# A change to a kernel

A Trainium2 kernel in raw Bass. Each change is traced through the code before it is run; then its result is given, and at the end why.

## The inputs

From the reference program:

~~~python
D_MODEL = 1024
BATCH = 1
SEQ = 512
DEPTH = 1
CTX_LEN = 256
GRID_W = 64
EXPAND = 2
D_INNER = EXPAND * D_MODEL
D_FOURIER = D_INNER // 4
FOURIER_GROUP = 64
N_FOURIER_GROUPS = D_FOURIER // FOURIER_GROUP
D_SSD = D_INNER - D_FOURIER
SSD_HEAD_DIM = 64
N_SSD_HEADS = D_SSD // SSD_HEAD_DIM
N_BC_GROUPS = 4
HEADS_PER_GROUP = N_SSD_HEADS // N_BC_GROUPS
D_STATE = 128
CONV_K = 3
CONV_CH = D_SSD + 2 * N_BC_GROUPS * D_STATE
CHUNK = 128
D_PROJ = 2 * D_FOURIER + D_SSD + CONV_CH + 2 * N_SSD_HEADS
PROJ_SPLITS = (D_FOURIER, 2 * D_FOURIER, 2 * D_FOURIER + D_SSD, 2 * D_FOURIER + D_SSD + CONV_CH)
EPS = 1e-6
DEPTH_2 = 2
HEAD_DIM = 64
HG_HEADS = 4
HG_WIDTH = HG_HEADS * HEAD_DIM
HG_CHUNK = 64
ATT_HEADS = 8
ATT_KV_HEADS = 2
ATT_WIDTH = ATT_HEADS * HEAD_DIM
ATT_KV_WIDTH = ATT_KV_HEADS * HEAD_DIM
WINDOW = 128
ROPE_THETA = 10000.0
SG_GROUPS = 4
SG_WIDTH = SG_GROUPS * HEAD_DIM
SG_CHUNK = 128
MIX_WIDTH = HG_WIDTH + ATT_WIDTH + SG_WIDTH
D_FF = 2816
N_NORMS = 8
def setup_inputs(seed=0):
    out = dict(first_inputs(seed))
    for name, value in second_inputs(seed + 1).items():
        if name != "x":
            out[name + "_2"] = value
    return out
def setup_inputs(seed=0):
    import zlib
    import numpy as np
    out = dict(_drawn_inputs(seed))
    spreads = {}
    factors = {'ctx': 8.0,
     'c_ctx': 8.0,
     'conv_b': 4.689,
     'd_skip': 4.04,
     'ssd_norm_w': 2.971,
     'b_fourier': 24.215,
     'attn_sinks_2': 8.0,
     'sg_ln_gain_2': 3.16,
     'hgrn_norm_gain_2': 3.584}
    for name, (base, spread) in spreads.items():
        noise = np.random.default_rng([zlib.crc32(name.encode()), seed]).standard_normal(out[name].shape)
        drawn = base * np.exp(spread * noise) if base else spread * noise
        out[name] = __import__('jax').numpy.asarray(drawn.astype(out[name].dtype))
    for name, factor in factors.items():
        out[name] = (out[name] * factor).astype(out[name].dtype)
    return out
~~~

## The kernel

This version passes the check below. Parts that the changes do not touch are left out, as marked.

~~~python
from contextlib import ExitStack
import numpy as np
import concourse.bass as bass
from concourse import mybir
F32 = mybir.dt.float32
F32R = mybir.dt.float32r
I32 = mybir.dt.int32
U8 = mybir.dt.uint8
ALU = mybir.AluOpType
ACT = mybir.ActivationFunctionType
AX = mybir.AxisListType
P = 128
SEQ = 512
CTX = 256
HALF = SEQ // 2
D = 1024
KT = D // P
EPS = 1e-6
SLOTS = 3
ADA_SLOTS = 7
ADA_SPLIT = 4
TURNED = 7
# ... lines 23 to 26 left out
UNIT = 8
# ... lines 28 to 44 left out
ADA_T = 3 * KT
# ... lines 46 to 49 left out
DT0, B0, XS0, C0, U0, ZF0, IN1A_T = 0, 1, 5, 17, 21, 25, 29
# ... lines 51 to 62 left out
WHOLE_UNITS = ADA_T * KT // UNIT
ADA_UNITS = WHOLE_UNITS * 2 // 3
ADA_WHOLE = (3, 5, 7, 9, 11, 13)
ADA_SLOT = {0: 0, 1: 1, 2: 2, 4: 3, 6: 0, 8: 1, 10: 2, 12: 3, 14: 2, 15: 3}
# ... lines 67 to 76 left out
    bank, earlier, last, ring = [], [], {}, 0
# ... lines 78 to 103 left out
    def done(self, name, *keys, bank_of=None):
        s = self.sem(name)
        self.n[name] += 1
        for key in keys:
            assert (name, key) not in self.values, (name, key)
            self.values[name, key] = self.n[name]
        if bank_of is not None:
            self.freed[bank_of] = (name, self.n[name])
        return s, 1
    def after(self, name, key):
        if self.counted is None:
            return self.sem(name), 1
        return self.sem(name), self.counted[0][name, key]
# ... lines 117 to 122 left out
C_ID, C_ONE, C_BLK, C_ROT, C_TRI, C_BELOW = range(0, 6 * P, P)
# ... lines 124 to 161 left out
P1_NORM, P1_ADA, P1_CONV, P1_CB, P1_SSD, P1_BF = 0, 8, 32, 32 + 180, 32 + 180 + 20, 32 + 180 + 32
P1_FIN, P1_C, P1_D, P1_DTB = P1_BF + 4, P1_BF + 12, P1_BF + 28, P1_BF + 52
P1_COLS = P1_DTB + 2
def build(nc, a, out, counted, stages):
    first_block, first_tile, units = stream_plan(stages)
    acc_of, earlier = accumulators(stages)
    ctx = ExitStack()
    with ctx:
        ev = Events(nc, ctx, counted)
        done, after, bank_free = ev.done, ev.after, ev.bank_free
        base = -(-nc.sbuf_base // 32) * 32
        def at(name, offset, shape, dt=F32):
            return nc.alloc_sbuf_tensor_at(name, [P, *shape], dt, offset=base + offset)
        def loads(*names):
            return {n: ctx.enter_context(nc.semaphore(f"loaded_{n}")) for n in names}
        KB = 1024
# ... lines 178 to 184 left out
        CONST = 96 * KB
        DYN = CONST + 15 * KB
        table = at("table", CONST, [C_COLS])
        masks = at("masks", CONST + 5 * KB, [len(LEVELS) + 1, P], U8)
        below = at("below", CONST + 4128, [P], U8)
        dt_tok = at("dt_tok", CONST + 4256, [4, HEADS])
        ident2 = at("ident2", CONST + 4640, [64], F32R)
        pairs = at("pairs", CONST + 13 * KB + 1536, [64], F32R)
        masks_f = at("masks_f", DYN + 28 * KB, [len(LEVELS) + 1, P])
        par2 = at("par2", CONST + 6 * KB, [DEPTH, P2_COLS])
        lower = at("lower", CONST + 6 * KB + 640, [DEPTH, 2, 2])
        small = at("small", CONST + 6 * KB + 704, [80])
        cos_t = at("cos_t", CONST + 7 * KB, [SEQ])
        sin_t = at("sin_t", CONST + 9 * KB, [SEQ])
        inv_rms = at("inv_rms", CONST + 11 * KB, [SEQ])
        sq_sum = at("sq_sum", CONST + 13 * KB, [SEQ])
        tmp = [at(f"tmp{i}", DYN + 88 * KB + 2 * KB * i, [SEQ]) for i in range(3)]
        SM = DYN + 94 * KB
# ... lines 203 to 246 left out
        cum = at("cum", CONST + 7 * KB, [SEQ + CTX])
        dft_c = at("dft_c", CONST + 10 * KB, [2 * P])
        tot_diag = at("tot_diag", CONST + 11 * KB, [4, DT_ROWS])
# ... lines 250 to 267 left out
        bias_rows = at("bias_rows", CONST + 13 * KB, [DT_ROWS // 16, P], F32R)
        bias_pieces = at("bias_pieces", DYN + 86 * KB, [DT_ROWS // 16, P])
        states = at("states", CONST + 7 * KB, [2, GC])
        y_part = at("y_part", CONST + 10 * KB, [2, GC])
        mix_hi2 = at("mix_hi2", DYN, [MIX_T - KT, SEQ], F32R)
        mix_lo2 = at("mix_lo2", DYN + 16 * KB, [MIX_T - KT, SEQ], F32R)
        par1 = at("par1", SM, [P1_COLS])
        mod = at("mod", SM + 1216, [ADA_T, 2])
# ... lines 276 to 278 left out
        ctx_w_tok = at("ctx_w_tok", SM + 2240, [2, DT_ROWS])
        dt_small = at("dt_small", SM + 2624, [8])
        ada_raw = [at(f"ada_raw{i}", o, [UNIT, P]) for i, o in
                   enumerate((36 * KB, 40 * KB, 44 * KB, DYN + 72 * KB, DYN + 76 * KB, DYN + 36 * KB, DYN + 88 * KB))]
# ... lines 283 to 290 stand in the diff
        ctx_total = at("ctx_total", DYN + 27 * KB, [CTX])
        ple_raw = at("ple_raw", DYN + 16 * KB, [PLE_T, SEQ])
        ple_hi = at("ple_hi", DYN + 20 * KB, [PLE_T, SEQ], F32R)
        ple_lo = at("ple_lo", DYN + 24 * KB, [PLE_T, SEQ], F32R)
        diagonal = [at(f"diagonal{i}", DYN + 92 * KB + KB * i, [2, P]) for i in range(2)]
        ident = table[:, C_ID:C_ID + P]
        ones = table[:, C_ONE:C_ONE + P]
        blk64 = table[:, C_BLK:C_BLK + P]
        rot = table[:, C_ROT:C_ROT + P]
        banks = ctx.enter_context(nc.psum_tensor("banks", [P, 8, SEQ], F32))
        bank = [banks[:, i] for i in range(8)]
        acc = bank
        norm_bank = bank[4]
        mix_bank = bank[5:]
        rot_bank = [bank[i] for i in (2, 7, 4, 7, 6)]
# ... lines 306 to 312 stand in the diff
        unit_split = ctx.enter_context(nc.semaphore("unit_split"))
        ld = loads("par1", "ctx", "dft_c", "dft_t", "x_again", "table", "masks", "par2", "pos", "h", *[f"mix{i}" for i in range(DEPTH)],
                   *[f"ple{i}" for i in range(DEPTH)])
        stored = ctx.enter_context(nc.semaphore("stored"))
        block = ctx.enter_context(nc.Block())
        def ada_loaded(u):
            return ada_landed[u % ADA_SLOTS], 16 * (u // ADA_SLOTS + 1)
        def unit_loaded(u):
            return raw_loaded[u % SLOTS], 16 * ((u - WHOLE_UNITS) // SLOTS + 1)
        split_units = units - WHOLE_UNITS
# ... lines 323 to 327 left out
        def _(sp):
            for u in range(WHOLE_UNITS):
                if u in (12, 16):
# ... lines 331 to 337 stand in the diff
                    sp.wait_ge(unit_split, r * SLOTS + (i + 1 - SLOTS))
                    sp.dma_start(raw[:, i], a["stream"][r * SLOTS + (WHOLE_UNITS + i)]).then_inc(raw_loaded[i], 16)
            for k in range(0, KT, 2):
                sp.wait_ge(*after("h_new", ("last", k + 1)))
                sp.dma_start(out[:, k:k + 2], h[:, k:k + 2]).then_inc(stored, 16)
            sp.wait_ge(stored, 16 * (KT // 2))
        @block.gpsimd
        def _(pool):
            unit_high = ev.sem("unit_high")
            split = [WHOLE_UNITS]
# ... lines 348 to 351 left out
            def low_parts(upto):
                while split[0] < upto:
                    u = split[0]
                    pool.wait_ge(unit_high, u + 1 - WHOLE_UNITS)
                    low_part(u % SLOTS).then_inc(unit_split, 1)
                    split[0] += 1
            def own_terms(g):
                pool.wait_ge(*after("cb_diag", ("x_own", g)))
                pool.tensor_tensor(y_tok[g][:, :, :].rearrange("p i (h f) -> p i h f", f=64),
                                   x_tok[:, :, g * GC:(g + 1) * GC].rearrange("p i (h f) -> p i h f", f=64),
                                   dt_tok[:, :, 6 * g:6 * g + 6].unsqueeze(3).broadcast_to([P, 4, 6, 64]), ALU.mult)\
# ... lines 363 to 375 left out
            for v in range(-6, HEADS):
                g, j = divmod(v + 6, 6)
                if g < GROUPS:
# ... lines 379 to 382 left out
                    elif j <= 4:
# ... lines 384 to 388 left out
            def low_rounds(upto):
                low_parts(min(upto, split[0] + (WHOLE_UNITS - split[0]) % SLOTS))
                begin, end = (split[0] - WHOLE_UNITS) // SLOTS, (upto - WHOLE_UNITS) // SLOTS
                if begin < end:
# ... lines 393 to 396 left out
                    split[0] = WHOLE_UNITS + end * SLOTS
                low_parts(upto)
            low_parts(WHOLE_UNITS + SLOTS * -(-(units_at("out1", 0) + 1 - WHOLE_UNITS) // SLOTS))
# ... lines 400 to 406 left out
        def units_to(q):
            layer, n = q
            return first_block[(("gu", layer, 0), ("in2", layer), ("gu", layer, 1), ("gate", layer))[n]] // UNIT
        @block.scalar
        def _(act):
            cast, last_copy = [WHOLE_UNITS], []
            def high_parts(upto):
                while cast[0] < min(upto, units):
                    u = cast[0]
                    act.wait_ge(*unit_loaded(u))
                    if u >= WHOLE_UNITS + SLOTS:
                        act.wait_ge(*after("product", ("unit", u - SLOTS)))
                    act.activation(whi[:, u % SLOTS], raw[:, u % SLOTS], ACT.Copy)\
                        .then_inc(*done("unit_high", ("unit", u)))
                    cast[0] += 1
            def tile_ready(stage, m, k):
                used = (first_block[stage] + (m + 1) * k) // UNIT
                high_parts(used + SLOTS - 1)
                act.wait_ge(*after("product", (stage, m)))
# ... lines 426 to 437 left out
            def inverse_halves(key):
                for e in range(2):
                    dst = inv_rms[:, e * HALF:e * HALF + HALF]
                    act.wait_ge(*after("summed", (key, e)))
                    act.activation(dst, bank[4 + e][:, 0:HALF], ACT.Ln, scale=1.0 / D, bias=eps).then_inc(*done("log", (key, e)))
# ... lines 443 to 466 left out
            def inverse_root(*sums):
                for key, n, src, dst in sums:
                    act.wait_ge(*after("summed", key))
# ... lines 470 to 523 left out
            def attention_masks(layer):
                act.activation(ident_r[:], ident, ACT.Copy)
                act.activation(mask_r[:], table[:, C_AMASK:C_AMASK + 2 * P], ACT.Copy, scale=1.0 / SCALE)\
                    .then_inc(*done("att_exp", (layer, "mask")))
            def attention(layer):
# ... lines 529 to 550 left out
                for i in range(16 + 2):
# ... lines 552 to 558 left out
                    elif i in (2, 3):
                        gating_high(layer, i - 2)
                    elif i in (7, 10):
# ... lines 562 to 580 left out
            def first_block_act():
                act.dma_start(par1[:, :], a["par1"]).then_inc(ld["par1"], 16)
                act.dma_start(h[:, :, :], a["x"].rearrange("p (k t) -> p k t", t=SEQ)).then_inc(ld["h"], 16)
# ... lines 584 to 590 stand in the diff
                log_and_exp()
                def ada_high(u):
                    act.wait_ge(*ada_loaded(u))
                    if u in ADA_BEFORE:
                        act.wait_ge(*after("product", ("unit", ADA_BEFORE[u])))
# ... lines 596 to 607 stand in the diff
                        act.wait_ge(*after("start_step", ("x_normed", k // 4)))
                    act.activation(x_scaled[:, k], x_scaled[:, k], ACT.Identity, bias=mod[:, k, 0:1], scale=in_scale[:, k, 0:1])\
                        .then_inc(*done("in_high", ("x_in", k)))
# ... lines 611 to 624 left out
                inverse_root(("x", D, norm_bank[:], norm_bank[:]))
                ada_high(6)
                inverse_root(("ctx", D, mix_bank[0][:, 0:CTX], mix_bank[0][:, 0:CTX]))
                ada_high(8)
                rows_out(0)
                ada_high(10)
                rows_out(1)
                rows_out(2)
                high_parts(WHOLE_UNITS + 1)
# ... lines 634 to 639 left out
                rows_out(3)
                modulated(2)
                modulated(3)
                high_parts(WHOLE_UNITS + 2)
# ... lines 644 to 654 stand in the diff
                    tile_ready("in1a", m, KT)
                    t = first_tile["in1a"] + m
                    if m == DT0:
                        act.activation(dt_raw[:, 0:SEQ], acc[acc_of[t]][:], ACT.Identity, bias=par1[:, P1_DTB:P1_DTB + 1])\
                            .then_inc(*done("dt_raw", 0, bank_of=t))
                        act.activation(dt_raw[:, SEQ:], ctx_bank[0][:, 0:CTX], ACT.Identity,
                                       bias=par1[:, P1_DTB:P1_DTB + 1]).then_inc(*done("dt_raw", 1))
                    elif U0 <= m < ZF0:
                        act.activation(u_in[:, m - U0], acc[acc_of[t]][:], ACT.Copy).then_inc(*done("u", m - U0, bank_of=t))
                    elif m >= ZF0:
                        act.activation(zf[:, m - ZF0], acc[acc_of[t]][:], ACT.Silu).then_inc(*done("zf", m - ZF0, bank_of=t))
                    if B0 + 1 <= m <= U0:
                        conv_out(m - 1)
                    if B0 + 2 <= m:
                        conv_tokens(m - 2)
                    if m == U0:
                        act.wait_ge(*after("conv_out", C0 + 3))
                        act.dma_start(dft_t[:, :, :], a["dft_t"].rearrange("p (i t) -> p i t", t=SEQ)).then_inc(ld["dft_t"], 16)
                    if m == U0 + 1:
# ... lines 674 to 690 left out
                for n in range(2 * GROUPS):
                    g, d = divmod(n, 2)
# ... lines 693 to 697 left out
                for v in range(-6, HEADS):
                    g, j = divmod(v + 6, 6)
# ... lines 700 to 713 left out
                    if g < GROUPS and j % 2:
                        m = 3 * g + j // 2
                        t = first_tile["in1b"] + m
                        act.wait_ge(*after("product", ("in1b", m)))
# ... lines 718 to 720 left out
                    if v == 0:
                        act.wait_ge(*after("dt_step", ("dt_rows", 0)))
                        act.dma_start(pos[:].bitcast(I32), a["positions"].broadcast_to([P, SEQ])).then_inc(ld["pos"], 16)
# ... lines 724 to 737 left out
                    if v >= 0 and v % 6 == 0:
                        act.wait_ge(*after("zs", v // 2 + 2))
                        act.activation(zs[:, v // 2:v // 2 + 3], zs[:, v // 2:v // 2 + 3], ACT.Silu).then_inc(*done("zs_silu", v // 6))
# ... lines 741 to 752 left out
                for m in range(KT):
                    if m < OUT1_LEADS:
                        high_parts(first_block["out1"] // UNIT + OUT1_LEADS * MIX_T // UNIT + SLOTS - 1)
                        act.wait_ge(*after("product", ("out1", m)))
# ... lines 757 to 764 left out
            def conv_out(m):
# ... lines 766 to 768 left out
                if m >= C0:
                    act.activation(c_x[:, n], buf[:, 0:SEQ], ACT.Silu, bias=b).then_inc(*done("conv_out", m))
                elif m < XS0:
                    act.activation(b_x[:, n], buf[:, 0:SEQ], ACT.Silu, bias=b)
                    act.activation(buf[:, SEQ:], buf[:, SEQ:], ACT.Silu, bias=b).then_inc(*done("conv_out", m))
                else:
                    act.activation(buf[:, :], buf[:, :], ACT.Silu, bias=b).then_inc(*done("conv_out", m))
            def conv_tokens(m):
# ... lines 777 to 785 left out
                act.activation(dst, mix_bank[2][:, 0:CTX].rearrange("p (i f) -> p i f", f=P), ACT.Copy)\
                    .then_inc(*done("conv_tok", m))
# ... lines 788 to 808 left out
            def mix1_high_part(t):
                act.wait_ge(*after("mix1", t))
                if t == 0:
                    act.wait_ge(*after("product", ("in1b", ST - 1)))
# ... lines 813 to 856 left out
            for layer in range(DEPTH):
                for s in range(4):
# ... lines 859 to 866 left out
                    if s in (0, 2):
                        gu = ("gu", layer, s // 2)
                        for j in range(FT):
                            tile_ready(gu, 2 * j + 1, KT)
                            act.wait_ge(*after("gate_scaled", (q, j)))
                            act.activation(tmp[0][:], tmp[0][:], ACT.Silu).then_inc(*done("silu", (q, j)))
# ... lines 873 to 911 left out
                            tile_ready(("gate", layer), m, KT)
# ... lines 913 to 928 left out
        def _(v):
# ... lines 930 to 1017 left out
            def hgrn_level(layer, n):
# ... lines 1019 to 1025 left out
                d, qs, ks = halves(diff[:, :, :]), halves(z[:, 0:2]), halves(key_k[:, :, :])
# ... lines 1027 to 1084 left out
            def attention(layer):
# ... lines 1086 to 1099 left out
                def probabilities(i):
# ... lines 1101 to 1106 left out
                    v.tensor_tensor(diagonal[i % 2][:, :, :], ident.unsqueeze(1).broadcast_to([P, 2, P]),
                                    st[:, 6].unsqueeze(2).broadcast_to([P, 2, P]), ALU.mult).then_inc(*done("att_scaled", (layer, i)))
# ... lines 1109 to 1138 left out
            def gating_out(layer):
                for g in range(2):
                    v.wait_ge(*after("sg_pe", ("sg_mixed", (layer, g))))
                    bias = mixpar[:, M2_SGB + g * P:M2_SGB + (g + 1) * P].unsqueeze(1).broadcast_to([P, 4, P])
# ... lines 1143 to 1148 left out
            def prepare():
# ... lines 1150 to 1166 left out
                v.tensor_tensor(small[:, 8:12].rearrange("p (l g) -> p l g", l=2), small[:, 8:12].rearrange("p (l g) -> p l g", l=2),
                                small[:, 6:8].unsqueeze(1).broadcast_to([P, 2, 2]), ALU.mult).then_inc(*done("prepared", "probs"))
# ... lines 1169 to 1213 left out
            def first_block_dve():
                v.wait_ge(*after("c_silu", "high"))
                v.tensor_tensor(c_parts[:, :, 2:4], c_silu[:, :, :], c_parts[:, :, 0:2].bitcast(F32), ALU.subtract)\
                    .then_inc(*done("start_step", ("c_low", 0)))
                def ada_low(u):
                    v.wait_ge(*after("ada_high", u))
                    if u in ADA_BEFORE:
                        v.wait_ge(*after("product", ("unit", ADA_BEFORE[u])))
                    v.tensor_tensor(ada_lo[:, ADA_SLOT[u]], ada_raw[u % ADA_SLOTS][:, :, :], ada_hi[:, ADA_SLOT[u]].bitcast(F32),
                                    ALU.subtract).then_inc(*done("ada_low", u))
# ... lines 1224 to 1226 left out
                def normed(key, dst, src, inverse):
                    n, t = src.shape[1:]
                    v.tensor_tensor(dst, src, inverse.unsqueeze(1).broadcast_to([P, n, t]), ALU.mult)\
                        .then_inc(*done("start_step", ("x_normed", key)))
                def modulation_half(e):
                    new, scales, k = slice(0, 12) if e == 0 else slice(12, 16), slice(8 + 4 * e, 12 + 4 * e), slice(4 * e, 4 * e + 4)
                    n = new.stop - new.start
                    v.wait_ge(*after("mod_turned", e))
                    v.tensor_tensor(mod[:, new], bank[TURNED][:, 2 * new.start:2 * new.stop].rearrange("p (m c) -> p m c", c=2),
                                    par1[:, P1_ADA + new.start:P1_ADA + new.stop].unsqueeze(2).broadcast_to([P, n, 2]), ALU.add)\
                        .then_inc(*done("start_step", ("mod", e)))
                    v.wait_ge(*after("start_step", ("mod", e)))
                    v.scalar_tensor_tensor(in_scale[:, k], mod[:, scales], 1.0,
# ... lines 1240 to 1245 stand in the diff
                def in_low(k):
                    for c, (src, hi, lo) in enumerate(((x_scaled, xhi, xlo), (ctx_scaled, ctx_hi, ctx_lo))):
                        v.wait_ge(*after("in_high", (k, c)))
                        v.tensor_tensor(lo[:, k], src[:, k], hi[:, k].bitcast(F32), ALU.subtract).then_inc(*done("in_low", (k, c)))
                ada_low(0)
                ada_low(1)
                for e in range(2):
                    squares_added(("x", e), x_total[e][:], x_sq[:, 4 * e:4 * e + 4])
                ada_low(2)
                squares_added("ctx", ctx_total[:], ctx_sq[:, :, :])
                v.wait_ge(ld["table"], 16)
                v.tensor_tensor(join[0:4], ident[0:4, 0:2], ident[0:4, 2:4], ALU.add).then_inc(*done("start_step", ("c_low", "join")))
                ada_low(4)
                ada_low(6)
                v.wait_ge(*after("inverse", "x"))
                normed(0, x_scaled[:, 0:4], h[:, 0:4], norm_bank[:])
                ada_low(8)
                ada_low(10)
# ... lines 1264 to 1268 left out
                ada_low(12)
                ada_low(14)
                ctx_modulated(0)
                ada_low(15)
# ... lines 1273 to 1278 left out
                for k in range(4, KT):
                    in_low(k - 2)
                    ctx_modulated(k)
                in_low(KT - 2)
# ... lines 1283 to 1297 stand in the diff
                wave_form(2)
                wave_low(0)
                wave_low(1)
                wave_form(3)
# ... lines 1302 to 1304 left out
                for n in range(2 * GROUPS):
                    g, d = divmod(n, 2)
                    if n >= 2:
                        v.wait_ge(*after("state", n - 2))
                    v.tensor_tensor(ctx_weighted[n % 2][:, :, :].rearrange("p i (h f) -> p i h f", f=64),
                                    ctx_tok[:, :, g * GC:(g + 1) * GC].rearrange("p i (h f) -> p i h f", f=64),
                                    ctx_w_tok[:, :, d * HEADS + 6 * g:d * HEADS + 6 * g + 6].unsqueeze(3)
                                    .broadcast_to([P, 2, 6, 64]), ALU.mult).then_inc(*done("ctx_weighted", n))
                for m in range(FT4):
                    t = first_tile["four"] + m
                    v.wait_ge(*after("product", ("four", m)))
                    v.scalar_tensor_tensor(zf[:, m], acc[acc_of[t]][:], par1[:, P1_BF + m:P1_BF + m + 1], zf[:, m],
# ... lines 1317 to 1321 left out
                for s in range(-6, HEADS):
                    g, j = divmod(s + 6, 6)
# ... lines 1324 to 1349 left out
                for m in range(KT):
                    t = first_tile["out1"] + m
                    v.wait_ge(*after("product", ("out1", m)))
                    v.scalar_tensor_tensor(h[:, m], acc[acc_of[t]][:], mod[:, 2 * KT + m, 0:1], h[:, m], ALU.mult, ALU.add)\
# ... lines 1354 to 1359 left out
            def convolve(m):
                t = first_tile["in1a"] + m
                w = par1[:, P1_CONV + 9 * (m - B0):P1_CONV + 9 * (m - B0) + 9]
                buf = conv[m % 2]
                v.wait_ge(*after("product", ("in1a", m)))
                if m >= B0 + 2:
                    v.wait_ge(*after("conv_out" if m - 2 >= C0 else "conv_turned", m - 2))
# ... lines 1367 to 1370 left out
                for tap in (0, 1, 2, 3, 5, 6, 7, 8):
# ... lines 1372 to 1375 left out
                    v.scalar_tensor_tensor(dst[:, ys, xs_], src[:, yi, xi], w[:, tap:tap + 1], dst[:, ys, xs_],
                                           ALU.mult, ALU.add)\
                        .then_inc(*(done("conv", m, bank_of=t) if tap == 8 and m >= C0 else
                                    done("conv_tap", (m, tap), bank_of=t if tap == 8 else None)))
                    last = tap
                if m < C0:
# ... lines 1382 to 1451 left out
            def own_scale(g):
# ... lines 1453 to 1455 left out
                v.tensor_tensor(cbd, cbt[g % 2][:, :, :],
                                ident.unsqueeze(1).broadcast_to([P, 4, P]), ALU.mult).then_inc(*done("cb_diag", (g, 0)))
# ... lines 1458 to 1524 left out
            for layer in range(DEPTH):
                for s in range(4):
# ... lines 1527 to 1535 left out
                    if s in (0, 2):
                        gu = ("gu", layer, s // 2)
                        for j in range(FT):
                            t = first_tile[gu] + 2 * j
                            v.wait_ge(*after("product", (gu, 2 * j)))
                            v.tensor_tensor(tmp[0][:], acc[acc_of[t]][:], inv_rms[:], ALU.mult)\
                                .then_inc(*done("gate_scaled", (q, j), bank_of=t))
                            v.wait_ge(*after("product", (gu, 2 * j + 1)))
# ... lines 1544 to 1554 left out
                    elif s == 1:
                        def projected(m):
                            t = first_tile["in2", layer] + m
                            v.wait_ge(*after("product", (("in2", layer), m)))
# ... lines 1559 to 1585 left out
                    else:
                        for m in range(KT):
                            t = first_tile["gate", layer] + m
                            v.wait_ge(*after("product", (("gate", layer), m)))
# ... lines 1590 to 1597 left out
                        for m in range(KT):
                            t = first_tile["proj", layer] + m
                            v.wait_ge(*after("product", (("proj", layer), m)))
# ... lines 1601 to 1613 left out
        def _(pe):
            def product(stage, tiles, k_tiles, hi, lo, source, key, after_first=None, leading=False, after_tile=None):
# ... lines 1616 to 1618 left out
                for ms, k in order:
                    x_h, x_l = (hi[:, k], lo[:, k]) if hi is not None else (mix1_hi(k), mix1_lo(k))
                    if leading and k == 0 and ms[0] == 0:
                        for e in range(2):
                            s = slice(e * HALF, e * HALF + HALF)
                            for m in ms:
                                t = first_tile[stage] + m
                                if e == 0 and earlier[t] is not None:
                                    pe.wait_ge(*(bank_free(earlier[t]) or (ev.sem("product"), 1)))
                                u, i = place(stage, m, k, k_tiles, leads)
                                if e == 0:
                                    pe.wait_ge(unit_split, u + 1 - WHOLE_UNITS)
# ... lines 1631 to 1636 left out
                    for m in ms if not (leading and k == 0 and ms[0] == 0) else []:
                        t = first_tile[stage] + m
                        if k == 0 and earlier[t] is not None:
                            pe.wait_ge(*(bank_free(earlier[t]) or (ev.sem("product"), 1)))
                        u, i = place(stage, m, k, k_tiles, leads)
                        if i == 0 or k == 0:
                            pe.wait_ge(unit_split, u + 1 - WHOLE_UNITS)
# ... lines 1644 to 1650 left out
                    for m in ms:
# ... lines 1652 to 1660 left out
                        if keys:
                            mm.then_inc(*done("product", *keys))
# ... lines 1663 to 1668 left out
            def sum_features(key, last, dst=None, srcs=None, lhs=None):
# ... lines 1670 to 1674 left out
                mm.then_inc(*done("summed", key))
            def sum_squares(key, name, q):
                if name == "h_sq":
                    pe.wait_ge(*after("sq_added", (name, q, KT - 1)))
                    pe.matmul(norm_bank[:], ones, sq_sum[:], start=True, stop=True).then_inc(*done("summed", key))
                else:
# ... lines 1681 to 1689 left out
                    for e, s in enumerate(halves):
                        pe.wait_ge(*after(name, (q, KT - 1, e)))
                        pe.matmul(bank[4 + e][:, 0:HALF], ones, tmp[1 + (KT - 1) % 2][:, s], start=False, stop=True)\
                            .then_inc(*done("summed", (key, e)))
# ... lines 1694 to 1697 left out
            def hgrn_scores(layer, n):
# ... lines 1699 to 1704 left out
                qs, ks = (z[:, 0:2], key_k[:, :, :]) if n == 0 else (q_dec[:, :, :], k_dec[:, :, :])
# ... lines 1706 to 1761 left out
            def attention(layer):
                def score(i):
# ... lines 1764 to 1768 left out
                    elif i == 0:
# ... lines 1770 to 1782 left out
                def turn_probs(i):
# ... lines 1784 to 1786 left out
                    elif i == 1:
# ... lines 1788 to 1796 left out
                def values(i):
                    t, n = divmod(i, 4)
# ... lines 1799 to 1801 left out
                    elif n == 0 and t == 1:
# ... lines 1803 to 1824 left out
            def gating_step(layer, m):
                if m == 12:
                    pe.wait_ge(*after("sg_act", ("gelu", layer)))
                    for g in range(2):
                        mm = pe.matmul(acc[2][:], ones, z[:, 10 + g], start=(g == 0), stop=(g == 1))
                    mm.then_inc(*done("sg_pe", ("ln_mean", layer)))
                elif m == 13:
                    sum_features((layer, "ln"), after("sg_act", ("ln_sq", layer)), acc[3][:], [ln_sq[:, 0], ln_sq[:, 1]])
                elif m == 15:
# ... lines 1834 to 1837 left out
                elif m == 16:
# ... lines 1839 to 1847 left out
            def first_block_pe():
                pe.wait_ge(*after("start_step", ("c_low", 0)))
                def modulation(u):
                    n, k = divmod(2 * u, KT)
                    if u in ADA_SLOT:
                        pe.wait_ge(*after("ada_low", u))
                        for part in (ada_hi, ada_lo):
                            for i in range(2):
                                mm = pe.matmul(mod_bank[n][0:4, :], c_parts[:, k + i], part[:, ADA_SLOT[u], 4 * i:4 * i + 4],
                                               start=(k == 0 and i == 0 and part is ada_hi),
                                               stop=(k == KT - 2 and i == 1 and part is ada_lo), skip_group_check=True)
                    else:
                        pe.wait_ge(*ada_loaded(u))
                        for i in range(2):
# ... lines 1862 to 1890 stand in the diff
                pe.wait_ge(*after("x_added", ("x", 0)))
                sum_features("x", after("x_added", ("x", 1)), norm_bank[:], [total[:] for total in x_total])
                modulation(4)
                sum_features("ctx", after("x_added", "ctx"), mix_bank[0][:, 0:CTX], [ctx_total[:]])
                for u in range(5, 12):
                    modulation(u)
                    if u in (9, 11):
                        turn_rows(0 if u == 9 else 1)
                turn_rows(2)
                for u in range(12, ADA_UNITS):
                    modulation(u)
                in_leads(lambda: turn_rows(3))
# ... lines 1903 to 1913 stand in the diff
                    wave_tokens(j)
                    if j >= 2:
                        wave(j - 2)
# ... lines 1917 to 1921 left out
                product("four", FT4, FT4, four_hi, four_lo, "four", lambda k: k,
# ... lines 1923 to 1926 left out
            def rest_of_out():
                for m in range(OUT1_LEADS, KT):
# ... lines 1929 to 1931 left out
                    for k in range(MIX_T):
                        u, i = place("out1", m, k, MIX_T, OUT1_LEADS)
                        if i == 0:
                            pe.wait_ge(unit_split, u + 1 - WHOLE_UNITS)
# ... lines 1936 to 1939 left out
                        keys = [("unit", u)] * (i == UNIT - 1) + [("out1", m)] * (k == MIX_T - 1)
                        if keys:
                            mm.then_inc(*done("product", *keys))
# ... lines 1943 to 1951 left out
            def in_leads(turn_last):
                for k in range(KT):
                    for m in range(IN1A_LEADS):
                        u, i = place("in1a", m, k, KT, IN1A_LEADS)
                        dst, cdst = acc[acc_of[first_tile["in1a"] + m]][:], ctx_bank[m][:, 0:CTX]
                        if i == 0:
                            pe.wait_ge(unit_split, u + 1 - WHOLE_UNITS)
# ... lines 1959 to 1968 left out
                        keys = [("unit", u)] * (i == UNIT - 1) + [("in1a", m)] * last
                        if keys:
                            mm.then_inc(*done("product", *keys))
                    if k == 0:
                        turn_last()
            def in_tile(stage, m, with_ctx):
                t, u = first_tile[stage] + m, first_block[stage] // UNIT + m
                dst, cdst = acc[acc_of[t]][:], ctx_bank[m % 2][:, 0:CTX]
                if counted and earlier[t] >= ADA_T:
# ... lines 1978 to 1980 left out
                pe.wait_ge(unit_split, u + 1 - WHOLE_UNITS)
# ... lines 1982 to 1988 left out
                        pe.matmul(cdst, w_h, ctx_lo[:, k], start=False, stop=False)
                        pe.matmul(cdst, w_l, ctx_hi[:, k], start=False, stop=last)
                    mm = pe.matmul(dst, w_l, xhi[:, k], start=False, stop=last)
# ... lines 1992 to 1998 stand in the diff
                    mm = pe.transpose(mix_bank[2][:, i * P:(i + 1) * P], buf[:, SEQ + i * P:SEQ + (i + 1) * P], ident)
                mm.then_inc(*done("conv_turned", m))
            def wave_tokens(j):
                if j == 0:
                    pe.wait_ge(ld["dft_c"], 16)
                    pe.wait_ge(*after("conv_tok", C0 - 1))
                    pe.wait_ge(*after("u", FT4 - 1))
                else:
                    pe.wait_ge(*after("wave_act", ("wave_tok_out", j - 1)))
                for i in range(4):
                    mm = pe.matmul(bank[6 + i // 2][:, i % 2 * 2 * P:(i % 2 + 1) * 2 * P], u_in[:, j, i * P:(i + 1) * P], dft_c[:, :],
                                   start=True, stop=True)
                mm.then_inc(*done("four", ("wave_tok", j)))
            def wave(j):
                if j == 0:
                    pe.wait_ge(ld["dft_t"], 16)
                    pe.wait_ge(*after("conv", C0 - 1))
                elif j == 2:
# ... lines 2017 to 2022 left out
            def turn_steps():
                pe.wait_ge(*after("dt_step", ("dt_weight", 0)))
                pe.wait_ge(*after("zf", 1))
                for i in range(6):
                    pe.transpose(bank[1][:, i * 64:(i + 1) * 64], dt[2][0:64, i * P:(i + 1) * P], ident[0:64, 0:64])
                pe.wait_ge(*after("dt_act", "decay"))
                for n, src in enumerate((dt_raw, dt[1])):
                    for i in range(4):
                        c = (4 * n + i) * 64
                        mm = pe.transpose(bank[2][:, c:c + 64], src[0:64, i * P:(i + 1) * P], ident[0:64, 0:64])
                mm.then_inc(*done("dt_turned", 0))
            def ssd():
                def zs_half(m, half, between=None):
                    t, u = first_tile["in1b"] + m, units_at("in1b", m)
                    if half == 0:
                        if counted:
                            pe.wait_ge(*bank_free(earlier[t]))
                        pe.wait_ge(unit_split, u + 1 - WHOLE_UNITS)
# ... lines 2041 to 2047 left out
                    if half:
                        mm.then_inc(*done("product", ("unit", u), ("in1b", m)))
                def rows(hd):
# ... lines 2051 to 2058 left out
                    for d, b in enumerate((4 + hd % 2, 6)):
                        r = d * HEADS + hd
                        one_row = ident2[:, r:r + 1].broadcast_to([P, P])
                        pe.matmul(bank[b], one_row, cum_rows[:], start=True, stop=False)
                        c = r % 16 * 4
                        mm = pe.matmul(bank[b].rearrange("p (i f) -> p i f", f=P), bias_rows[:, r // 16],
                                       pairs[:, c:c + 4].unsqueeze(2).broadcast_to([P, 4, P]), start=False, stop=True)
                    mm.then_inc(*done("ssd_rows", hd))
                def cb(g):
# ... lines 2068 to 2075 left out
                    if g == 0:
                        pe.wait_ge(*after("dt_step", ("tot_diag", 0)))
                        pe.matmul(bank[3][:, 0:4 * DT_ROWS], ones[0:64], tot_diag[0:64].rearrange("p i r -> p (i r)"),
                                  start=True, stop=True).then_inc(*done("cb", ("decay_rows", 0)))
                def y_off(g, c):
                    if c:
                        pe.wait_ge(*after("states", (g, c)))
                    else:
# ... lines 2084 to 2086 left out
                        elif g >= 3:
# ... lines 2088 to 2118 left out
                def out_part(ks):
                    for k in ks:
                        for m in range(OUT1_LEADS):
# ... lines 2122 to 2125 left out
                            if m == 0:
                                if i == 0:
                                    pe.wait_ge(unit_split, u + 1 - WHOLE_UNITS)
# ... lines 2129 to 2134 left out
                            if keys:
                                mm.then_inc(*done("product", *keys))
# ... lines 2137 to 2177 left out
                        product(("gate", layer), KT, KT, xhi, xlo, "x", tile, pre_sum, True)
# ... lines 2179 to 2222 left out
def lay_out_first(i, into):
# ... lines 2224 to 2227 left out
    ada = blocks_of(i["w_ada"][0]).reshape(ADA_T // 4, 4, KT, P, P).transpose(0, 2, 1, 3, 4).reshape(-1, P, P)
# ... lines 2229 to 2274 left out
~~~

## The check

Each version is built for the chip and then run in the instruction-level simulator with its race detector on. The run must end, and the outputs must be finite and agree with the reference within bounds. A version can fail by a data race, a semaphore race, a deadlock, NaN or inf, wrong values, a read of memory that it has not written, or a refusal by the build. The simulator fills memory that was never written with NaN and refuses most reads of bytes that still belong to an earlier tile. The race detector takes semaphore waits and drains, with what follows from them, as order. Queue order serves between TensorE's matmuls and transposes, except in the row-tile case below; on another engine it does not order a compute instruction's write after an earlier compute instruction's read, whatever the distance. It also counts as data races, when nothing orders them, two engines on one PSUM bank and 32-partition quadrant, reads included; two matmuls from different row tiles of one tiling mode into one bank and quadrant; and two Pool instructions in which different Q7 cores both read or both write the same 16 partitions, the cores being counted from each operand's start partition. A wait on an engine's compute instruction covers its earlier compute instructions. Most reads of SBUF or PSUM bytes last written under another tensor's name are refused, padding included.

## Change 1, to the kernel above

~~~diff
--- before.py
+++ after.py
@@ -283,8 +283,8 @@
         ada_hi = at("ada_hi", 48 * KB, [ADA_SPLIT, UNIT, P], F32R)
         ada_lo = at("ada_lo", 64 * KB, [ADA_SPLIT, UNIT, P], F32R)
         mod_rows = at("mod_rows", DYN + 40 * KB, [D * 2])
-        gate_rows = at("gate_rows", DYN + 32 * KB, [D])
-        c_silu = at("c_silu", DYN + 24 * KB, [KT, 2])
+        gate_sum = at("gate_sum", CONST + 11 * KB, [2, SEQ])
+        c_silu = par1[:, P1_C:P1_C + 2 * KT].rearrange("p (k c) -> p k c", c=2)
         c_parts = at("c_parts", DYN + 24 * KB + 64, [KT, 4], F32R)
         join = at("join", DYN + 24 * KB + 192, [2])
         x_total = [inv_rms, sq_sum]
@@ -306,7 +306,7 @@
         turn_bank = [norm_bank, mix_bank[2]]
         inv_post = banks[:, 4:6, 0:HALF]
         y_normed = banks[:, 4:6, HALF:SEQ]
-        mod_bank = [bank[i] for i in (0, 1, 2, 3, 6, 7)]
+        mod_bank = [bank[i] for i in range(4)]
         ctx_bank = [norm_bank, mix_bank[0]]
         raw_loaded = [ctx.enter_context(nc.semaphore(f"raw_loaded{i}")) for i in range(SLOTS)]
         ada_landed = [ctx.enter_context(nc.semaphore(f"ada_loaded{i}")) for i in range(ADA_SLOTS)]
@@ -331,7 +331,8 @@
                     for i in ((0,) if u == 12 else (1, 2)):
                         sp.dma_start(raw[:, i], a["stream"][WHOLE_UNITS + i]).then_inc(raw_loaded[i], 16)
                 if u >= ADA_SLOTS:
-                    sp.wait_ge(*(after("ada_low", u - ADA_SLOTS) if u - ADA_SLOTS in ADA_SLOT else after("product", ("unit", u - ADA_SLOTS))))
+                    sp.wait_ge(*(after("ada_low", u - ADA_SLOTS) if u - ADA_SLOTS in ADA_SLOT else
+                                 after("product", ("unit", u - ADA_SLOTS)) if u - ADA_SLOTS < ADA_UNITS else after("gate_added", (u - ADA_SLOTS, 1))))
                 sp.dma_start(ada_raw[u % ADA_SLOTS][:, :, :], a["stream"][u]).then_inc(ada_landed[u % ADA_SLOTS], 16)
             with sp.Fori(1, split_units // SLOTS) as r:
                 for i in range(SLOTS):
@@ -584,7 +585,7 @@
                 act.dma_start(ctx_raw[:, :, :], a["ctx"].rearrange("p (k t) -> p k t", t=CTX)).then_inc(ld["ctx"], 16)
                 act.dma_start(table[:, :], a["table"]).then_inc(ld["table"], 16)
                 act.wait_ge(ld["par1"], 16)
-                act.activation(c_silu[:, :, :], par1[:, P1_C:P1_C + 2 * KT].rearrange("p (k c) -> p k c", c=2), ACT.Silu)\
+                act.activation(c_silu, c_silu, ACT.Silu)\
                     .then_inc(*done("c_silu", 0))
                 act.wait_ge(*after("c_silu", 0))
                 act.activation(c_parts[:, :, 0:2], c_silu[:, :, :], ACT.Copy).then_inc(*done("c_silu", "high"))
@@ -596,12 +597,7 @@
                     act.activation(ada_hi[:, ADA_SLOT[u]], ada_raw[u % ADA_SLOTS][:, :, :], ACT.Copy).then_inc(*done("ada_high", u))
                 def rows_out(n):
                     act.wait_ge(*after("product", ("ada", n)))
-                    if n < 4:
-                        act.activation(mod_rows[0:4, n * SEQ:(n + 1) * SEQ], mod_bank[n][0:4, :], ACT.Copy)\
-                            .then_inc(*done("mod_rows", n))
-                    else:
-                        act.activation(gate_rows[0:2, (n - 4) * SEQ:(n - 3) * SEQ], mod_bank[n][0:2, :], ACT.Copy)\
-                            .then_inc(*done("mod_rows", n))
+                    act.activation(mod_rows[0:4, n * SEQ:(n + 1) * SEQ], mod_bank[n][0:4, :], ACT.Copy).then_inc(*done("mod_rows", n))
                 def modulated(k):
                     if k in (0, 4):
                         act.wait_ge(*after("start_step", ("in_scale", k // 4)))
@@ -644,11 +640,8 @@
                 for k in range(4, KT):
                     modulated(k)
                 high_parts(WHOLE_UNITS + SLOTS)
-                rows_out(4)
                 for m in range(IN1A_T):
-                    if m == 2:
-                        rows_out(5)
-                    elif m == 6:
+                    if m == 6:
                         lower_bounds()
                     if m >= ZF0:
                         wave_tokens(m - ZF0)
@@ -1240,6 +1233,18 @@
                                            par1[:, P1_NORM + 4 * e:P1_NORM + 4 * e + 4].unsqueeze(2).broadcast_to([P, 4, 2]),
                                            ALU.add, ALU.mult).then_inc(*done("start_step", ("in_scale", e)))
                     v.wait_ge(*after("start_step", ("in_scale", e)))
+                def gate_terms(u):
+                    n, pair = divmod(u - ADA_UNITS, KT // 2)
+                    v.wait_ge(*ada_loaded(u))
+                    for i in range(2):
+                        k = 2 * pair + i
+                        w = ada_raw[u % ADA_SLOTS][:, 4 * i:4 * i + 4].rearrange("p j f -> p (j f)")
+                        if k == 0:
+                            v.tensor_scalar(gate_sum[:, n], w, c_silu[:, k, 0:1], None, ALU.mult).then_inc(*done("gate_added", (u, i)))
+                        else:
+                            v.wait_ge(*after("gate_added", (u, i - 1) if i else (u - 1, 1)))
+                            v.scalar_tensor_tensor(gate_sum[:, n], w, c_silu[:, k, 0:1], gate_sum[:, n], ALU.mult, ALU.add)\
+                                .then_inc(*done("gate_added", (u, i)))
                 def ctx_modulated(k):
                     v.tensor_scalar(ctx_scaled[:, k], ctx_scaled[:, k], in_scale[:, k, 1:2], mod[:, k, 1:2], ALU.mult, ALU.add)\
                         .then_inc(*done("in_scaled", (k, 1)))
@@ -1283,15 +1288,17 @@
                 in_low(KT - 1)
                 v.wait_ge(ld["masks"], 16)
                 v.tensor_copy(masks[:, :, :], masks_f[:, :, :]).then_inc(*done("masks", 0))
+                v.wait_ge(*after("summed", "x"))
+                for u in range(ADA_UNITS, WHOLE_UNITS):
+                    gate_terms(u)
                 for m in range(B0, U0):
                     if m == B0 + 5:
                         prepare()
-                    if m == B0 + 2:
-                        v.wait_ge(*after("mod_turned", "gate"))
-                        v.tensor_tensor(mod[:, 2 * KT:], bank[6][:, 0:2 * KT].rearrange("p (m c) -> p m c", c=2),
-                                        par1[:, P1_ADA + 2 * KT:P1_ADA + ADA_T].unsqueeze(2).broadcast_to([P, KT, 2]), ALU.add)\
-                            .then_inc(*done("start_step", ("mod", "gate")))
                     convolve(m)
+                v.wait_ge(*after("mod_turned", "gate"))
+                v.tensor_tensor(mod[:, 2 * KT:], bank[6][:, 0:2 * KT].rearrange("p (m c) -> p m c", c=2),
+                                par1[:, P1_ADA + 2 * KT:P1_ADA + ADA_T].unsqueeze(2).broadcast_to([P, KT, 2]), ALU.add)\
+                    .then_inc(*done("start_step", ("mod", "gate")))
                 step_sizes()
                 wave_form(0)
                 wave_form(1)
@@ -1862,29 +1869,22 @@
                             mm = pe.matmul(mod_bank[n][0:2, :], c_silu[:, k + i], ada_raw[u % ADA_SLOTS][:, 4 * i:4 * i + 4],
                                            start=False, stop=(k == KT - 2 and i == 1), skip_group_check=True)
                     mm.then_inc(*done("product", ("unit", u), *([("ada", n)] if k == KT - 2 else [])))
-                def gate_rows_part(n, ks):
-                    for k in ks:
-                        u = (n * KT + k) // 2
-                        if k % 2 == 0:
-                            pe.wait_ge(*ada_loaded(u))
-                        mm = pe.matmul(mod_bank[n][0:2, :], c_silu[:, k], ada_raw[u % ADA_SLOTS][:, k % 2 * 4:k % 2 * 4 + 4],
-                                       start=(k == 0), stop=(k == KT - 1))
-                        if k % 2:
-                            mm.then_inc(*done("product", ("unit", u), *([("ada", n)] if k == KT - 1 else [])))
+                def gate_columns():
+                    pe.wait_ge(*after("gate_added", (WHOLE_UNITS - 1, 1)))
+                    pe.wait_ge(*after("conv_tok", C0 - 1))
+                    for m in range(KT):
+                        mm = pe.matmul(bank[6][:, 2 * m:2 * m + 2], gate_sum[:, m // 4, m % 4 * P:m % 4 * P + P], ones[:, 0:2],
+                                       start=True, stop=True)
+                    mm.then_inc(*done("mod_turned", "gate"))
                 def turn_rows(n):
                     pe.wait_ge(*after("mod_rows", n))
                     if n == 0:
                         pe.wait_ge(*after("start_step", ("c_low", "join")))
                     for m in range(4 * n, 4 * n + 4):
-                        if n < 4:
-                            mm = pe.matmul(bank[TURNED][:, 2 * m:2 * m + 2], mod_rows[0:4, m * P:(m + 1) * P], join[0:4],
-                                           start=True, stop=True)
-                        else:
-                            c = m - 2 * KT
-                            mm = pe.matmul(bank[6][:, 2 * c:2 * c + 2], gate_rows[0:2, c * P:(c + 1) * P], ident[0:2, 0:2],
-                                           start=True, stop=True)
-                    if n in (2, 3, 5):
-                        mm.then_inc(*done("mod_turned", {2: 0, 3: 1, 5: "gate"}[n]))
+                        mm = pe.matmul(bank[TURNED][:, 2 * m:2 * m + 2], mod_rows[0:4, m * P:(m + 1) * P], join[0:4],
+                                       start=True, stop=True)
+                    if n in (2, 3):
+                        mm.then_inc(*done("mod_turned", n - 2))
                 for u in range(4):
                     modulation(u)
                 pe.wait_ge(ld["table"], 16)
@@ -1903,11 +1903,8 @@
                 for m in range(ZF0):
                     if m >= IN1A_LEADS:
                         in_tile("in1a", m, m < C0)
-                    if m < 2:
-                        gate_rows_part(4 + m, range(KT))
-                    elif m == 2:
-                        turn_rows(4)
-                        turn_rows(5)
+                    if m == U0 + 1:
+                        gate_columns()
                     if B0 <= m - 2 < C0:
                         turn_conv(m - 2)
                 for j in range(FT4):
@@ -1992,7 +1989,7 @@
                 mm.then_inc(*done("product", ("unit", u), (stage, m)))
             def turn_conv(m):
                 pe.wait_ge(*after("conv_out", m))
-                pe.wait_ge(*(after("conv_tok", m - 1) if m > B0 else after("start_step", ("mod", "gate"))))
+                pe.wait_ge(*(after("conv_tok", m - 1) if m > B0 else after("start_step", ("mod", 1))))
                 buf = conv[m % 2]
                 turn(mix_bank[1], buf if m >= XS0 else b_x[:, m - B0])
                 for i in range(2):
~~~

### Trace

1. The hunks in order.
 - Buffers: `gate_rows` goes. `gate_sum` is [2,512] F32, 4 KiB at CONST+11 KB. `c_silu` becomes a view of 16 columns of `par1`.
 - `mod_bank` shrinks to banks 0-3.
 - SP: the refill of an ADA slot last used by unit 16 or later waits `gate_added`.
 - ACT: Silu of `c_silu` in place; `rows_out` handles n<4 only; `rows_out(4)` and `rows_out(5)` go.
 - DVE: `gate_terms` is added; the gate add into `mod` moves behind all `convolve` calls.
 - PE: `gate_columns` (bank 6) replaces `gate_rows_part` and `turn_rows(4/5)`, and runs at m == U0+1 = 22.
 - `turn_conv(B0)` waits ("mod", 1) in place of ("mod", "gate").

2. `c_silu` in `par1`. P1_C = P1_BF+12 and P1_D = P1_BF+28, so the view is exactly 16 columns and touches no neighbour. ACT waits `ld["par1"]`, writes in place element on element, and waits c_silu 0 before the copy. DVE waits "high", and PE waits c_low 0 behind it. The tensor name is `par1` for the DMA, the writer and the readers. Closed.

3. Arithmetic. WHOLE_UNITS = 24 and ADA_UNITS = 16, so `gate_terms` runs u = 16..23.
 - u=16 gives n=0, pair 0, k=0,1. u=19 gives k=6,7. u=20 gives n=1, k=0. u=23 ends at k=7.
 - The layout `reshape(ADA_T // 4, 4, KT, P, P).transpose(0, 2, 1, 3, 4)` puts four output blocks per k, so blocks 4i..4i+3 are k = 2·pair+i. `w` is [128,512], which matches `gate_sum[:, n]`.
 - The matmul with `ones[:, 0:2]` sums the 128 partitions into [128,2] for each m. Both columns hold the c=0 result. The printed consumer is `mod[:, 2 * KT + m, 0:1]`, so column 1 is not needed there. The values agree.

4. Chaining on DVE. Each later term waits the previous `gate_added`, (u,0) for i=1 and (u-1,1) for i=0. At u=20 the k==0 branch writes the other half without a wait on the previous term, and reads nothing of it. Its operands are SBUF fp32 with a [P,1] fp32 scalar, which is legal on VectorE. Closed.

5. Does `gate_sum` hit `inv_rms`/`sq_sum`, used as `x_total`? DVE waits `after("summed", "x")` before the first write, and that PE sum is their reader. `dft_c` is 10..11 KB and ends where `gate_sum` starts. `tot_diag` (11 KB) and `bias_rows` (13 KB) overlap it. The printed `dt_step` keys suggest `tot_diag` is made in `step_sizes()`, which follows DVE's wait on mod_turned "gate", issued after PE's reads. `pairs` at 13 KB+1536 also lies inside; its writer is left out, so that is not decided.

6. SP refills. u=7..22 wait for units 0..15 as before. u=23 waits gate_added (16,1). Can this cycle? DVE reaches unit 16 after `in_low(7)`, which needs the modulation and mod_turned 1. PE gives that after the first k of `in_leads`, using the stream unit preloaded at u=12. Units 27 onward wait on SP, but nothing before `gate_terms(16)` visibly needs them. Unit 23's landing slot is 23%7 = 2, value 16·4 = 64; unit 16 is slot 2, value 48. No cycle.

7. ACT lost its waits on products ("ada",4) and ("ada",5). Could it overwrite `ada_raw` early? `dt_raw` at m=0 waits product 0 only, and that product comes from `in_leads`, independent of `gate_terms`. The address of `dt_raw` is left out. Conv outputs follow DVE's `convolve`, whose later waits on its own taps cover the earlier gate reads. A conflict is possible only through the unseen address.

8. Bank 6 at the front. `turn_conv(1)` is now the first printed user of bank 6 after the start, and bank 7 was read by DVE for ("mod",1), which it waits. Later `turn_conv` calls end at m=18 (conv 16). `gate_columns` waits `conv_tok` C0-1 = 16, ACT's last such read of banks 6 and 7. The front closes.

9. DVE side of the hand-off. After `convolve(20)` DVE waits mod_turned "gate" and reads bank 6. PE reaches `gate_columns` at m=22, needing conv_tok 16 and gate_added (23,1), both before DVE's wait. Bank frees for tiles through 22 come from earlier convolutions or ACT. There is no deadlock.

10. Bank 6 at the back. After tiles 23 and 24 PE calls `wave_tokens(0)`, writing `bank[6 + i // 2]`. Is it after DVE's read? Its waits are `ld["dft_c"]`, conv_tok 16 and `u` 3. None names ("mod","gate"); the removed `turn_conv` wait used to supply an order. The `u` 3 increment is ACT's at m=24. ACT's printed waits before it include `tile_ready`; its `conv_out(20)` body is partly left out, and conv 20 would precede the gate read anyway. A freed bank of conv 20 would also precede it. Order therefore needs an ACT wait on the gate add or on something DVE does after it, as in `step_sizes()`.

11. Can such a wait exist? The block `if m == U0 + 1:` on ACT is left out. It stands after the last conv Silu (`conv_out(20)` at m=21) and before the first zf Silu (m=25). The Trainium skill's activation page says to batch by table set, so this is the natural place for the Exp and Ln of the step sizes. A decay exponential there would wait a `dt_step` from DVE, after its bank 6 read, and would give `u` 3 the needed order. Its contents are not shown, so this stays open.

12. Weighing. Values, chain, slots and the front of bank 6 close. The riskiest access is PE's `wave_tokens(0)` write into bank 6 against DVE's gate read, which the printed waits do not order directly. The only order available runs through ACT's `u` increment behind a hidden step-size block. If it is missing, the failure is a PSUM data race. Lesser risks are the addresses of `dt_raw` and the writer of `pairs`. The forecast leans narrowly to the race, since no printed line orders the pair.

Verdict before the run: it fails with a data race (chance of passing: 48 in 100).

### Result

The version failed with a data race.

~~~text
PsumBankConflict: PSUM bank conflict (core 0): PE WRITE(banks) and the earlier DVE READ(banks) both use PSUM bank 6, partitions 0-31, and nothing orders them: the earlier instruction is DVE instruction #310 and engine PE is only synchronized with DVE instructions through #309.
Prior Instruction I-4536 : DVE TensorTensor wait:S[mod_turned]>=3 out=[dt.float32@mod_160_set+32:[[48, 128], [1, 16]]] in=[dt.float32@banks_set+3072:[[4096, 128], [1, 16]], dt.float32@par1_159_set+24:[[298, 128], [1, 8], [0, 2]]] op=AluOpType.add  update:S[start_step]++1
Current Instruction I-8854 :  PE Matmult wait:S[u]>=4 out=[dt.float32@banks_set+3072:[[4096, 128], [1, 256]]] in=[dt.float32@dft_c_125_set:[[256, 128], [1, 256]], dt.float32@u_in_128_set:[[2048, 128], [1, 128]]] start_tensor_calc=True stop_tensor_calc=True tile_size=(128, 128) tile_position=(0, 0) 
~~~

## Trying a fix

Step 10 found it. PE's `wave_tokens(0)` matmul, at `S[u]>=4`, writes bank 6, which DVE #310, the ("mod", "gate") add, reads; PE knows DVE only through #309. A repair can put that add's `start_step` before PE's first `wave_tokens` write.

~~~diff
--- before.py
+++ after.py
@@ -2001,4 +2001,5 @@
                     pe.wait_ge(*after("conv_tok", C0 - 1))
                     pe.wait_ge(*after("u", FT4 - 1))
+                    pe.wait_ge(*after("start_step", ("mod", "gate")))
                 else:
                     pe.wait_ge(*after("wave_act", ("wave_tok_out", j - 1)))
~~~

The new wait counts exactly the DVE add that reads bank 6. It cannot close a cycle: the add needs `gate_columns`, issued at m == 22, and `convolve(20)`, whose product PE has issued before `wave_tokens(0)`. The open risk is a second fault hidden so far: `gate_sum` covers `pairs` and `bias_rows`, and likely later writers of these stand in left-out lines. No printed line points to such a fault, so a pass is favoured. Chance of passing: 82 in 100.

The patched version passed the check.

The run confirms that the wait on ("mod", "gate") removes the reported conflict and closes no cycle; the patched version was not run on a chip. The patch cures the fault and keeps the whole change, giving up only an unsafe overlap of the first wave matmuls with the gate add. Anywhere earlier among the `j == 0` waits would serve as well. The forecast's risk about `pairs` and `bias_rows` rested on left-out lines and did not show.

## Why change 1 failed

The deciding rule, in the message and the Trainium skill's PSUM page, is that two engines on one bank and quadrant need a semaphore. Before the change the read stood at `m == B0 + 2`, and the wait in `turn_conv(B0)` covered it. On a chip, overlap raises PSUM_COLLISION with wrong read data, and an earlier PE write replaces the gate sums. The failing version was not run on a chip.

The trace in hindsight. The forecast was right, by the true pair. Step 10 decided it and holds: it found that "None names ("mod","gate")". Step 11 guessed, from left-out ACT lines, that the block there was "the natural place" for the Exp and Ln of the step sizes, whose wait on DVE could have given the order, and left it open; the message shows that no such order reached PE. Steps 5 and 7 left the writer of `pairs` and the address of `dt_raw` open; the patched version has both unchanged, so the check finds no fault there. Step 9's bank frees also rested partly on left-out lines; the passing run shows no deadlock there.

To carry over. When a PSUM read is moved later and the wait that covered it is swapped for another key, find the next access to that bank and quadrant from another engine. Require an order, by its own wait or through other engines' waits, that reaches the moved read itself and not only the instruction before it.
